# A change to a kernel

A Trainium2 kernel in Tile. Each change is traced through the code before it is run; then its result is given, and at the end why.

## The inputs

From the reference program:

~~~python
D_MODEL = 1024
BATCH = 1
SEQ = 2048
DEPTH = 1
CONV_CH = D_MODEL
CONV_K = 3
GMLP_CH = D_MODEL
GMLP_GROUPS = 8
GMLP_GROUP_CH = GMLP_CH // GMLP_GROUPS
CHUNK = 128
MEM_LEN = 256
XA_HEADS = 4
XA_HEAD_DIM = D_MODEL // XA_HEADS
XA_WIDTH = XA_HEADS * XA_HEAD_DIM
N_BRANCH = 3
W_IN_SIZES = (CONV_CH, CONV_CH, CONV_CH, GMLP_CH, GMLP_CH, XA_WIDTH, N_BRANCH * D_MODEL)
W_IN_COLS = sum(W_IN_SIZES)
W_IN_SPLITS = tuple(int(s) for s in np.cumsum(W_IN_SIZES)[:-1])
N_EXPERTS = 32
TOP_K = 4
D_FF = D_MODEL
SWIGLU_LIMIT = 7.0
SWIGLU_ALPHA = 1.702
LN_EPS = 1e-5
DEEPNORM_ALPHA = (2 * DEPTH) ** 0.25
DEEPNORM_BETA = (8 * DEPTH) ** -0.25
kernel_name = "hybrid_conv_gmlp_xattn_moe_deepnorm"
_first_inputs = setup_inputs
_narrow_inputs = setup_inputs
~~~

The reference program's inputs, by name, type and shape:

~~~text
x: float32 [1, 2048, 1024]
mem: float32 [1, 256, 1024]
w_in: float32 [1, 1024, 9216]
b_gate: float32 [1, 3072]
conv_w: float32 [1, 3, 1024]
gmlp_ws: float32 [1, 8, 128, 128]
gmlp_b: float32 [1, 8, 128]
gmlp_ln_g: float32 [1, 1024]
gmlp_ln_b: float32 [1, 1024]
mem_ln_g: float32 [1, 1024]
mem_ln_b: float32 [1, 1024]
w_kv: float32 [1, 1024, 2048]
w_conv_proj: float32 [1, 1024, 1024]
w_gmlp_proj: float32 [1, 1024, 1024]
w_xa_proj: float32 [1, 1024, 1024]
w_out: float32 [1, 1024, 1024]
ln1_g: float32 [1, 1024]
ln1_b: float32 [1, 1024]
w_router: float32 [1, 1024, 32]
b_router: float32 [1, 32]
w_gate_up: float32 [1, 32, 1024, 2048]
b_gate_up: float32 [1, 32, 2048]
w_down: float32 [1, 32, 1024, 1024]
b_down: float32 [1, 32, 1024]
ln2_g: float32 [1, 1024]
ln2_b: float32 [1, 1024]
~~~

## The kernel

This version passes the check below. Parts that the changes do not touch are left out, as marked.

~~~python
from contextlib import ExitStack
import concourse.bass as bass
import concourse.tile as tile
from concourse import mybir
from concourse.bass import ds
from concourse.masks import make_identity
from concourse._compat import with_exitstack
F32 = mybir.dt.float32
F32R = mybir.dt.float32r
BF16 = mybir.dt.bfloat16
I32 = mybir.dt.int32
U32 = mybir.dt.uint32
# ... lines 13 to 15 left out
PSUM = bass.MemoryType.PSUM
P = 128
D = 1024
KT = D // P
SEQ = 2048
TC = 512
NCHUNK = SEQ // TC
# ... lines 23 to 28 left out
UC = 256
NU = D // UC
# ... lines 31 to 33 left out
DUMMY = P
NROW = SEQ + DUMMY
LW = 32
LU = SEQ // P + 1
LSH = 12
NBLK = SEQ * TOPK // P + NE
CAPS = (552, 532, 476, 460, 416, 372, 344, 332, 324, 308, 304, 300, 288, 284, 272, 260,
        216, 212, 208, 196, 188, 188, 184, 176, 176, 160, 112, 104, 96, 80, 64, 52)
HALF = NE // 2
ORDER = tuple(r for i in range(HALF) for r in (NE - 1 - i, i))
COL_CB, COL_CC, COL_CH, COL_GU, COL_GV, COL_Q, COL_G = (i * D for i in range(7))
class Kern:
    def __init__(self, ctx, tc, a, out, dbg=None):
        self.ctx, self.tc, self.nc, self.a, self.out, self.dbg = ctx, tc, tc.nc, a, out, dbg or {}
        self.items = []
        self.bg = []
        self.scat = None
    def split(self, hi, lo, src):
# ... lines 52 to 58 stand in the diff
            self.nc.sync.dma_start(raw, src.rearrange("(k p) c -> p k c", p=P))
        return raw
    def half_unit(self):
        i, self.nhalf = self.nhalf, (self.nhalf + 1) % self.whalves
        wp, tag, bufs = (self.wp, "", 3) if i < 3 else (self.wp2, "2", self.whalves - 3)
        hi = wp.tile([P, KT // 2, UC], F32R, tag="whi" + tag, name="whi", bufs=bufs)
        lo = wp.tile([P, KT // 2, UC], F32R, tag="wlo" + tag, name="wlo", bufs=bufs)
        return hi, lo
    def split_half(self, raw, q):
        hi, lo = self.half_unit()
        self.split(hi, lo, raw[:, q * 4 : q * 4 + 4, :])
        return hi, lo
    def item(self, src, pe, epi=None, split=None):
        self.items.append((src, pe, epi, split or self.split_half))
    def run_items(self):
        items, self.items = self.items, []
        n = len(items)
        raws, parts = {}, {}
        wi = [i for i in range(n) if items[i][0] is not None]
        nl = ns = 0
        def load(upto):
            nonlocal nl
            while nl < min(upto, len(wi)):
                raws[wi[nl]] = self.load_unit(items[wi[nl]][0])
                nl += 1
# ... lines 84 to 102 stand in the diff
                self.bg.pop(0)()
            if items[i][2] is not None:
                items[i][2](ps)
    def mm_ch(self, parts, xh, xl, n, name="mm"):
        ps = self.pp.tile([P, 2, 512], F32, tag="mm", name=name)
        te = self.nc.tensor
        for q in range(2):
            hi, lo = parts[q]
            for ct in range(2):
                cs = slice(ct * P, ct * P + P)
                for k in range(4):
# ... lines 114 to 117 left out
                    te.matmul(o, hi[:, k, cs], xh[:, kk, :], start=first, stop=False)
                    te.matmul(o, hi[:, k, cs], xl[:, kk, :], start=False, stop=False)
                    te.matmul(o, lo[:, k, cs], xh[:, kk, :], start=False, stop=last)
        return ps
    def mm_tok(self, parts, xh, xl, name="mt"):
        ps = self.pp.tile([P, TT, UC], F32, tag="mm", name=name)
        te = self.nc.tensor
        for q in range(2):
            hi, lo = parts[q]
            for t in range(TT):
                tsl = slice(t * P, t * P + P)
# ... lines 129 to 137 left out
    def rstd(self, pool, v, n, name):
        ve = self.nc.vector
        hv = pool.tile([P, n], F32, tag=f"hv{n}", name="hv_" + name, bufs=2)
        ve.tensor_scalar(hv, v, EPS, None, ALU.add)
# ... lines 142 to 144 left out
        ve.tensor_scalar(y.bitcast(I32), s.bitcast(I32), -1.0, float(0x5F3759DF), ALU.mult, ALU.add)
        ve.tensor_scalar(hv, hv, -0.5, None, ALU.mult)
        for _ in range(3):
            ve.tensor_tensor(s, y, y, ALU.mult)
            ve.tensor_tensor(s, s, hv, ALU.mult)
            ve.scalar_tensor_tensor(y, s, 1.5, y, ALU.add, ALU.mult)
        return y
    def ln_stats(self, pool, x, mv, name):
        ve = self.nc.vector
# ... lines 154 to 157 left out
    def ln_affine(self, x, mean, rs, g, b):
        ve = self.nc.vector
        ve.scalar_tensor_tensor(x, x, mean, g, ALU.subtract, ALU.mult)
        ve.scalar_tensor_tensor(x, x, rs, b, ALU.mult, ALU.add)
# ... lines 162 to 165 left out
        self.bgate = cp.tile([P, 3 * KT], F32, name="bgate")
        self.convw = cp.tile([P, 3, KT], F32, name="convw")
        self.gam = cp.tile([P, KT], F32, name="gam")
        self.bet = cp.tile([P, KT], F32, name="bet")
        for j in range(3):
            nc.gpsimd.dma_start(self.convw[:, j, :], a["conv_w"][0, j].rearrange("(k p) -> p k", p=P), allow_slow_non_contiguous=True)
        nc.gpsimd.dma_start(self.bgate, a["b_gate"][0].rearrange("(k p) -> p k", p=P), allow_slow_non_contiguous=True)
        nc.gpsimd.dma_start(self.gam, a["gmlp_ln_g"][0].rearrange("(k p) -> p k", p=P), allow_slow_non_contiguous=True)
        nc.gpsimd.dma_start(self.bet, a["gmlp_ln_b"][0].rearrange("(k p) -> p k", p=P), allow_slow_non_contiguous=True)
# ... lines 175 to 181 stand in the diff
        self.ident = self.cp.tile([P, P], F32, name="ident")
# ... lines 183 to 188 stand in the diff
            self.pp = c2.enter_context(tc.tile_pool(name="pp", bufs=3, space=PSUM))
            self.pt = c2.enter_context(tc.tile_pool(name="pt", bufs=2, space=PSUM))
            self.wst = pa.tile([P, 2, KT, P], F32R, name="wst")
            self.b2 = pa.tile([P, KT, P], F32, name="b2")
            self.halo = pa.tile([P, KT, 2], F32, name="halo")
            self.bst = pa.tile([3 * NE, D], F32R, name="bst")
            self.gtt = pa.tile([3 * NE, TC], F32R, name="gtt")
            self.wr = pa.tile([P, KT, 2, NE], F32R, name="wr")
            self.brt = pa.tile([P, NE], F32, name="brt")
# ... lines 198 to 207 left out
            while self.bg:
                self.bg.pop(0)()
        with ExitStack() as c3:
            self.moe(c3)
# ... lines 212 to 217 left out
    def tr_psum(self, name):
        return self.pt.tile([P, 512], F32, tag="tr", name=name)
    def load_x(self, c):
        self.xm = self.pa.tile([P, TT, D], F32, tag="big", name="xm")
        for t in range(TT):
            row = c * TC + t * P
            self.nc.gpsimd.dma_start(self.xm[:, t, :], self.a["x"][0, row : row + P, :])
    def x_transpose(self, k):
        pt = self.tr_psum("xT")
        for t in range(TT):
            self.nc.tensor.transpose(pt[:, t * P : t * P + P], self.xm[:, t, k * P : k * P + P], self.ident)
        self.split(self.xh[:, k, :], self.xl[:, k, :], pt)
    def setup_tasks(self):
        nc, a, pa = self.nc, self.a, self.pa
        te, ve, se, gp = nc.tensor, nc.vector, nc.scalar, nc.gpsimd
        S = {}
        def load_mem():
            S["m"] = pa.tile([P, TT, D], F32, tag="Bh", name="mr")
            gp.dma_start(S["m"][:, 0:2, :], a["mem"][0].rearrange("(t p) d -> p t d", p=P))
# ... lines 237 to 244 left out
        def mem_tr():
            mt = pa.tile([P, 2, KT, MEM], F32R, tag="M", name="memT")
            self.mth, self.mtl = mt[:, 0], mt[:, 1]
            for k in range(0, KT, 2):
                pt = self.tr_psum("mT")
                for j in range(2):
                    for t in range(2):
                        te.transpose(pt[:, j * MEM + t * P : j * MEM + t * P + P], S["m"][:, t, (k + j) * P : (k + j) * P + P], self.ident)
                self.split(self.mth[:, k : k + 2, :], self.mtl[:, k : k + 2, :], pt.rearrange("p (j m) -> p j m", j=2))
# ... lines 254 to 256 left out
        def load_ws():
            S["w"] = pa.tile([P, KT, P], F32, tag="t4", name="wsr", bufs=2)
            gp.dma_start(S["w"], a["gmlp_ws"][0].rearrange("g t s -> t g s"))
            gp.affine_select(S["w"], S["w"], [[0, KT], [-1, P]], ALU.is_ge, 0.0, base=0, channel_multiplier=1)
            wrt = S["wr"] = pa.tile([P, KT, NE], F32, tag="u", name="wrt", bufs=1)
            gp.dma_start(wrt, a["w_router"][0].rearrange("(k p) e -> p k e", p=P))
            self.bcast_row(self.brt, a["b_router"][0])
        def ws_tr():
            self.split(self.wr[:, :, 0, :], self.wr[:, :, 1, :], S["wr"])
            S["f"] = pa.tile([P, KT, P], F32, tag="t4", name="wsf", bufs=2)
            for g in range(0, KT, 4):
                pt = self.tr_psum("wsT")
                for j in range(4):
                    te.transpose(pt[:, j * P : j * P + P], S["w"][:, g + j, :], self.ident)
                se.activation(S["f"][:, g : g + 4, :], pt.rearrange("p (g t) -> p g t", g=4), AF.Copy)
            self.split(self.wst[:, 0], self.wst[:, 1], S["f"])
            S["gb"] = pa.tile([P, KT, P], F32, tag="acc", name="gb")
            gp.dma_start(S["gb"], a["gmlp_b"][0].rearrange("g t -> (g t)").partition_broadcast(P))
        def ws_sum():
            ones = pa.tile([P, P], F32, tag="u", name="ones", bufs=1)
            ve.memset(ones, 1.0)
            for g in range(0, KT, 4):
                pr = self.tr_psum("rs")
                te.matmul(pr, ones, S["f"][:, g : g + 4, :].rearrange("p g t -> p (g t)"), start=True, stop=True)
                for j in range(4):
                    ve.scalar_tensor_tensor(self.b2[:, g + j, :], pr[:, j * P : j * P + P], self.bet[:, g + j : g + j + 1], S["gb"][:, g + j, :], ALU.mult, ALU.add)
        def load_bias():
            bd = S["bd"] = pa.tile([3 * NE, D], F32, tag="t4", name="bd", bufs=2)
            for i in range(3):
                gp.dma_start(bd[i * NE : i * NE + NE, :], a["b_down"][0])
        def bias():
            bd = S["bd"]
            se.activation(self.bst, bd, AF.Copy)
            mid = slice(NE, 2 * NE)
            bl = pa.tile([3 * NE, D], F32, tag="t4", name="bl", bufs=2)
# ... lines 292 to 294 left out
    def setup_items(self):
        nc, a, pa = self.nc, self.a, self.pa
        te, se = nc.tensor, nc.scalar
# ... lines 298 to 302 left out
        for which in range(2):
            for j in range(NU):
                c0 = which * D + j * UC
                self.item(a["w_kv"][0][:, c0 : c0 + UC], lambda w: self.mm_ch(w, self.mth, self.mtl, MEM), kv_epi(which, j))
        wq = {}
        def q_tr(h):
            def pe(raws):
                raw = raws[0]
                t = wq[h] = pa.tile([P, 2, 2, D], F32R, tag=("big", "M")[h % 2], name="wqT")
                for d in range(2):
                    for c4 in range(2):
                        pt = self.tr_psum("wqT")
                        for j in range(4):
                            te.transpose(pt[:, j * P : j * P + P], raw[:, c4 * 4 + j, d * P : d * P + P], self.ident)
                        cs = slice(c4 * 512, c4 * 512 + 512)
                        self.split(t[:, 0, d, cs], t[:, 1, d, cs], pt)
# ... lines 319 to 321 left out
        def q_mm(h):
            t = wq.pop(h)
            for c4 in range(2):
                stage = pa.tile([P, 4, HD], F32, tag="t4", name="mstage", bufs=2)
                for c2 in range(2):
                    ps = self.pp.tile([P, 2, 512], F32, tag="mm", name="mq")
                    for j in range(2):
                        c = c4 * 4 + c2 * 2 + j
                        o = ps[:, j, :HD]
                        cs = slice(c * P, c * P + P)
                        for d in range(2):
                            kk = 2 * h + d
                            te.matmul(o, t[:, 0, d, cs], self.kth[:, kk, :], start=d == 0, stop=False)
                            te.matmul(o, t[:, 0, d, cs], self.ktl[:, kk, :], start=False, stop=False)
                            te.matmul(o, t[:, 1, d, cs], self.kth[:, kk, :], start=False, stop=d == 1)
                    se.activation(stage[:, c2 * 2 : c2 * 2 + 2, :], ps[:, :, :HD], AF.Copy, scale=HD ** -0.5)
                nc.gpsimd.dma_start(self.md[c4 * 512 : c4 * 512 + 512, h * HD : h * HD + HD].rearrange("(k p) c -> p k c", p=P), stage)
        for h in range(HEADS):
            self.item(a["w_in"][0][:, COL_Q + h * HD : COL_Q + h * HD + HD], q_tr(h), None, split=lambda raw, q: raw)
        def v_pe(j):
            def pe(parts):
                for h2 in range(2):
                    stage = pa.tile([P, 4, UC], F32, tag="t4", name="vstage", bufs=2)
                    hi, lo = parts[h2]
                    for hh in range(2):
                        h = 2 * h2 + hh
                        ps = self.pp.tile([P, 2, 512], F32, tag="mm", name="mvv")
                        for mt in range(2):
                            o = ps[:, mt, :UC]
                            ms = slice(mt * P, mt * P + P)
# ... lines 352 to 357 left out
                        se.activation(stage[:, 2 * hh : 2 * hh + 2, :], ps[:, :, :UC], AF.Copy)
                    nc.gpsimd.dma_start(self.vd[h2 * 512 : h2 * 512 + 512, j * UC : j * UC + UC].rearrange("(k p) c -> p k c", p=P), stage)
# ... lines 360 to 362 left out
        for j in range(NU):
            self.item(a["w_xa_proj"][0][:, j * UC : j * UC + UC], v_pe(j))
    def routing_init(self):
        nc, tc, cp = self.nc, self.tc, self.cp
        gp, ve = nc.gpsimd, nc.vector
        self.lists = tc.dram_tile([NE * P * LW, 2], I32, name="lists")
        pa = self.pa
        lt = pa.tile([P, NE // 2, LU, 2], I32, tag="t4", name="lt", bufs=2)
        gp.memset(lt, 0.0)
        gp.iota(lt[:, :, :, 0], [[0, NE // 2], [0, LU]], base=SEQ, channel_multiplier=1)
        lv = self.lists.rearrange("(e p t) w -> p e (t w)", e=NE, p=P)
        for h in range(2):
            gp.dma_start(lv[:, h * NE // 2 : (h + 1) * NE // 2, : 2 * LU], lt.rearrange("p e t w -> p e (t w)"))
# ... lines 376 to 382 stand in the diff
        self.ones_b = cp.tile([P, P], BF16, name="ones_b")
        ve.memset(self.ones_b, 1.0)
        gp.affine_select(self.lower, self.ones_b, [[1, P]], ALU.is_gt, 0.0, base=0, channel_multiplier=-1)
        self.pad = cp.tile([P, 1], F32, name="pad")
        self.cum = cp.tile([P, NE], F32, name="cum")
        ve.memset(self.cum, 0.0)
    def router(self, t, th, tl):
        nc = self.nc
        te, ve = nc.tensor, nc.vector
# ... lines 392 to 401 left out
        ve.tensor_tensor(lg, ps[:, :NE], self.brt, ALU.add)
        ve.tensor_tensor(lg, ps[:, NE : 2 * NE], lg, ALU.add)
# ... lines 404 to 406 left out
        ve = self.nc.vector
# ... lines 408 to 411 left out
    def route_tasks(self, c, ts):
        nc, sm = self.nc, self.sm
        te, ve, se, gp = nc.tensor, nc.vector, nc.scalar, nc.gpsimd
        n, t0 = len(ts), ts[0]
        sl = slice(t0, t0 + n)
        S = {}
        def choose():
            gt = S["gt"] = sm.tile([P, n, TOPK], F32, tag="gt", name="gt")
            ve.tensor_tensor(gt, self.v8[:, sl, :TOPK], self.v8[:, sl, 0:1].to_broadcast([P, n, TOPK]), ALU.subtract)
            se.activation(gt, gt, AF.Exp)
# ... lines 422 to 431 left out
            ve.tensor_reduce(sel, eq.rearrange("p t k e -> p t e k"), AX.X, ALU.add)
            ve.tensor_copy(selb, sel.rearrange("p t e -> p (t e)"))
            for t in range(n):
                ve.tensor_copy(cumb[:, t * NE : t * NE + NE], self.cum)
                ve.tensor_tensor(self.cum, self.cum, sel[:, t, :], ALU.add)
        def place():
            eq, gt = S["eq"], S["gt"]
            ps = self.tr_psum("pos")
# ... lines 440 to 447 left out
            ve.tensor_reduce(pf, pq, AX.X, ALU.add)
# ... lines 449 to 455 left out
            ve.tensor_reduce(sg, gt, AX.X, ALU.add)
# ... lines 457 to 459 left out
            gp.iota(ent[:, :, :, 0], [[P, n], [0, TOPK]], base=c * TC + t0 * P, channel_multiplier=1)
            for t in range(n):
                for k in range(TOPK):
                    gp.memset(self.pad, 0.0)
                    i = gp.indirect_dma_start(
                        out=self.lists[:], out_offset=bass.IndirectOffsetOnAxis(ap=dst[:, t, k : k + 1], axis=0),
                        in_=ent[:, t, k, :], in_offset=None)
                    if self.scat is not None:
# ... lines 468 to 475 left out
            ve.tensor_reduce(g, pq.rearrange("p t k e -> p t e k"), AX.X, ALU.add)
            se.activation(gs[:, :, 0, :].bitcast(F32R), g, AF.Copy)
            ve.tensor_copy(gs[:, :, 1, :], gs[:, :, 0, :])
            ve.tensor_tensor(gs[:, :, 2, :], g, gs[:, :, 0, :], ALU.subtract)
        def spread():
            gs = S["gs"]
            pt = self.tr_psum("gT")
            for t in range(n):
                te.transpose(pt[: 3 * NE, t * P : t * P + P], gs[:, t].rearrange("p h e -> p (h e)"), self.ident)
            se.activation(self.gtt[:, t0 * P : (t0 + n) * P], pt[: 3 * NE, : n * P], AF.Copy)
        return [choose, place, spread]
    def yacc_init(self, c, t, r):
        nc = self.nc
        for q in range(2):
            ps = self.tr_psum("gb")
            nc.tensor.matmul(ps, self.gtt[:, t * P : t * P + P], self.bst[:, q * 512 : q * 512 + 512], start=True, stop=True)
# ... lines 492 to 498 stand in the diff
        cp = self.cp
        cb = sm.tile([P, NE], BF16, tag="cb", name="cb")
        ve.tensor_copy(cb, self.cum)
        ps = self.tr_psum("cnt")
        te.matmul(ps[:, :NE], self.ones_b, cb, start=True, stop=True)
        cnt = cp.tile([P, NE], F32, name="cnt")
        ve.tensor_copy(cnt, ps[:, :NE])
        key = cp.tile([P, NE], F32, name="key")
        ve.tensor_scalar(key, cnt, float(NE), None, ALU.mult)
# ... lines 508 to 511 left out
        ve.tensor_reduce(col[:, 0:1], tmp, AX.X, ALU.add)
        ve.tensor_tensor(tmp, cnt[:NE, :], self.ident[:NE, :NE], ALU.mult)
        ve.tensor_reduce(col[:, 1:2], tmp, AX.X, ALU.add)
        ve.tensor_scalar(tmp, key[:NE, :], col[:, 0:1], None, ALU.is_gt)
        ve.tensor_reduce(col[:, 2:3], tmp, AX.X, ALU.add)
        onehot = cp.tile([NE, NE], F32, name="onehot")
        ve.tensor_scalar(onehot, self.iota_e[:NE, :], col[:, 2:3], None, ALU.is_equal)
        lhs = cp.tile([NE, NE], F32, name="rlhs")
        ve.memset(lhs, 0.0)
        gp.iota(lhs[:, 0:1], [[0, 1]], base=0, channel_multiplier=1, allow_small_or_imprecise_dtypes=True)
        self.iota_c = lhs[:, 0:1]
        pe = self.tr_psum("eid")
        te.matmul(pe[:NE, :NE], lhs, onehot, start=True, stop=True)
        self.eid = cp.tile([1, NE], I32, name="eid")
# ... lines 526 to 540 stand in the diff
            if i == 0:
                e.fetch()
                for t in range(e.T):
# ... lines 544 to 560 stand in the diff
        caps = cp.tile([NE, NE], F32, name="caps")
        for r in range(NE):
            gp.memset(caps[:, r : r + 1], float(CAPS[r]))
        v = cp.tile([NE, 8], F32, name="ov")
        vi = cp.tile([NE, 2], I32, name="ovi")
        vb = cp.tile([NE, 2], BF16, name="ovb")
        cap, over, base, top, off = (v[:, i : i + 1] for i in range(5))
        ve.tensor_tensor(caps, caps, self.onehot, ALU.mult)
        ve.tensor_reduce(cap, caps, AX.X, ALU.add)
        ve.tensor_tensor(over, self.rcol[:, 1:2], cap, ALU.subtract)
        ve.tensor_scalar(over, over, 0.0, float(P - 1), ALU.max, ALU.add)
# ... lines 572 to 579 left out
        ve.tensor_tensor(top, base, over, ALU.add)
        ve.tensor_scalar(off, base, float(-P), None, ALU.mult)
        ve.tensor_tensor(off, off, cap, ALU.add)
        blk = cp.tile([NE, NBLK], F32, name="blk")
        gp.iota(blk, [[1, NBLK]], base=0, channel_multiplier=0, allow_small_or_imprecise_dtypes=True)
# ... lines 585 to 588 left out
        ve.tensor_scalar(mk[:, 1, :], blk, float(P), off, ALU.mult, ALU.add)
# ... lines 590 to 593 left out
        pt = self.tr_psum("ovt")
        te.matmul(pt[:, : 3 * NBLK], ones, mk.rearrange("e a b -> e (a b)"), start=True, stop=True)
        self.tabs = cp.tile([P, NBLK], F32, name="tabs")
        self.tabe = cp.tile([P, NBLK], I32, name="tabe")
        ve.tensor_copy(self.tabs, pt[:, NBLK : 2 * NBLK])
        ve.tensor_copy(self.tabe, pt[:, 2 * NBLK : 3 * NBLK])
        tot = cp.tile([1, 2], F32, name="tot")
        toti = cp.tile([1, 1], I32, name="toti")
        ve.tensor_reduce(tot[:, 0:1], pt[0:1, :NBLK], AX.X, ALU.add)
        ve.tensor_copy(toti, tot[:, 0:1])
        self.iota_p = cp.tile([P, 1], F32, name="iota_p")
# ... lines 605 to 632 stand in the diff
                e.gate_epi(ps, j)
            elif kind == "u":
                e.up_epi(ps, j)
            else:
                e.down_epi(ps, j)
        self.item((e, kind, j), pe, epi)
    def final(self, c4):
        nc, a = self.nc, self.a
        ve, se, gp = nc.vector, nc.scalar, nc.gpsimd
        pf = c4.enter_context(self.tc.tile_pool(name="pf", bufs=1))
        g = pf.tile([P, D], F32, name="ln2g")
        b = pf.tile([P, D], F32, name="ln2b")
        self.bcast_row(g, a["ln2_g"][0])
        self.bcast_row(b, a["ln2_b"][0])
# ... lines 647 to 653 stand in the diff
            rs = self.rstd(pf, mv[:, :, 1], G, "2")
            nm = pf.tile([P, G], F32, tag="nm", name="nm", bufs=2)
            ve.scalar_tensor_tensor(nm, mv[:, :, 0], -1.0, rs, ALU.mult, ALU.mult)
            for t in range(G):
                se.activation(y[:, t, :], y[:, t, :], AF.Identity, bias=nm[:, t : t + 1], scale=rs[:, t : t + 1])
                ve.tensor_tensor(y[:, t, :], y[:, t, :], g, ALU.mult)
                gp.tensor_tensor(y[:, t, :], y[:, t, :], b, ALU.add)
                row = (t0 + t) * P
                nc.scalar.dma_start(self.out[0, row : row + P, :], y[:, t, :])
class Chunk:
    def __init__(self, k, c):
        self.k, self.c = k, c
    def wcol(self, base, j):
        return self.k.a["w_in"][0][:, base + j * UC : base + j * UC + UC]
# ... lines 668 to 671 left out
    def emit(self, nxt):
        k, c = self.k, self.c
        a = k.a
        last = nxt is None
        if c == 0:
            early, late = k.setup_tasks()
            k.bg += early
# ... lines 679 to 681 left out
        for j in range(1, NU):
            for w in ("cc", "ch", "cb"):
                self.conv_item(w, j)
        if c == 0:
            k.item(None, lambda w: k.bg.extend(late))
            k.setup_items()
        for j in range(NU):
            k.item(self.wcol(COL_GV, j), self.zt, self.gv_epi(j))
        self.projections(0, a["w_conv_proj"][0], "y", range(NU))
        for j in range(NU):
# ... lines 692 to 694 left out
        self.projections(1, a["w_gmlp_proj"][0], "gm", range(NU))
        self.projections(2, k.vd, "pr", range(NU - 2))
        self.gate_item(2, NU - 2)
        self.gate_item(2, NU - 1)
        if not last:
            self.proj_item(2, k.vd, "pr", NU - 2, lambda: nxt.transposes(range(0, KT // 2)))
            self.proj_item(2, k.vd, "pr", NU - 1, lambda: nxt.transposes(range(KT // 2, KT)))
            nxt.conv_item("cc", 0)
            nxt.conv_item("ch", 0)
            for j in range(NU):
                k.item(a["w_out"][0][:, j * UC : j * UC + UC], lambda w: k.mm_tok(w, *self.mg), self.out_epi(j))
        else:
            self.wo = [None] * NU
            self.proj_item(2, k.vd, "pr", NU - 2)
            self.wo_item(0)
            self.wo_item(1)
            self.proj_item(2, k.vd, "pr", NU - 1)
# ... lines 712 to 723 left out
    def ch_epi(self, j):
        k, pa, ve, se = self.k, self.k.pa, self.k.nc.vector, self.k.nc.scalar
        def epi(ps):
            self.acc = pa.tile([P, 2, TC], F32, tag="acc", name="acc")
            for ct in range(2):
# ... lines 729 to 734 left out
                se.activation(acc, u[:, 2:], AF.Copy, scale=k.convw[:, 2, kk : kk + 1])
                ve.scalar_tensor_tensor(acc, u[:, 1 : TC + 1], k.convw[:, 1, kk : kk + 1], acc, ALU.mult, ALU.add)
                ve.scalar_tensor_tensor(acc, u[:, 0:TC], k.convw[:, 0, kk : kk + 1], acc, ALU.mult, ALU.add)
        return epi
    def cb_epi(self, j):
        k, ve = self.k, self.k.nc.vector
# ... lines 741 to 749 left out
    def gv_epi(self, j):
        k = self.k
        def epi(ps):
            if j == 0:
                self.gv = k.pa.tile([P, TT, D], F32, tag="big", name="gv")
            k.nc.scalar.activation(self.gv[:, :, j * UC : j * UC + UC], ps, AF.Gelu_apprx_tanh)
            if j == NU - 1:
                k.bg += [lambda t=t: self.gv_ln(t) for t in range(TT)]
        return epi
    def gv_ln(self, t):
        k, ve = self.k, self.k.nc.vector
# ... lines 761 to 768 left out
    def gate_item(self, b, j):
        self.k.item(self.wcol(COL_G + b * D, j), self.zx, self.gate_epi(b, j))
    def proj_item(self, b, w, src, j, extra=None):
# ... lines 772 to 777 left out
        k.item(w[:, j * UC : j * UC + UC], pe, self.proj_epi(b, j))
# ... lines 779 to 795 left out
    def proj_epi(self, b, j):
        k, ve = self.k, self.k.nc.vector
        def epi(ps):
# ... lines 799 to 803 left out
            for ct in range(2):
# ... lines 805 to 809 left out
                else:
                    ve.tensor_tensor(g, ps[:, ct, :], g, ALU.mult)
                    ve.tensor_tensor(m, m, g, ALU.add)
                if b == 2:
                    k.split(self.mg[0][:, kk, :], self.mg[1][:, kk, :], m)
            if b == 2 and j == NU - 1:
                self.r = k.pa.tile([P, TT, D], F32, tag="M", name="r")
                k.nc.gpsimd.dma_start(self.r, k.a["x"][0, self.c * TC : self.c * TC + TC].rearrange("(t p) d -> p t d", p=P))
                self.lw = k.pa.tile([P, 2, D], F32, tag="big", name="lw")
# ... lines 819 to 821 left out
    def gu_pe(self, j):
        k, te = self.k, self.k.nc.tensor
        def pe(w):
            ps = self.zx(w)
            fs = []
            for ct in range(2):
                g = 2 * j + ct
                f = k.tr_psum("f")
                gs = slice((g % 4) * P, (g % 4) * P + P)
# ... lines 831 to 836 left out
                fs.append(f)
            return ps, fs
        return pe
    def gu_epi(self, j):
        k, ve, se = self.k, self.k.nc.vector, self.k.nc.scalar
        def epi(r):
# ... lines 843 to 846 left out
            se.activation(gs, ps, AF.Gelu_apprx_tanh)
            for ct in range(2):
                kk = 2 * j + ct
                t = k.pa.tile([P, TT, P], F32, tag="u", name="ft", bufs=1)
                ve.scalar_tensor_tensor(
                    t, fs[ct].rearrange("p (n t) -> p n t", n=TT), k.gam[:, kk : kk + 1],
                    k.b2[:, kk : kk + 1, :].to_broadcast([P, TT, P]), ALU.mult, ALU.add)
# ... lines 854 to 857 left out
    def sc_epi(self, h):
        k, ve, se = self.k, self.k.nc.vector, self.k.nc.scalar
        def epi(ps):
            if h == 0:
                self.p = k.pa.tile([P, TT, D], F32, tag="big", name="probs")
# ... lines 863 to 865 left out
            for t in range(TT):
                se.activation(self.p[:, t, h * HD : h * HD + HD], ps[:, t, :], AF.Exp, bias=nm[:, t : t + 1], accum_out=sm[:, t : t + 1])
# ... lines 868 to 871 left out
            k.bg.append(lambda: self.p_tr(h))
        return epi
    def p_tr(self, h):
# ... lines 875 to 877 left out
        for mt in range(2):
            kk = 2 * h + mt
            pt = k.tr_psum("pT")
            for t in range(TT):
                k.nc.tensor.transpose(pt[:, t * P : t * P + P], self.p[:, t, kk * P : kk * P + P], k.ident)
            k.split(self.pr[0][:, kk, :], self.pr[1][:, kk, :], pt)
# ... lines 884 to 889 left out
    def out_epi(self, j):
        k, ve = self.k, self.k.nc.vector
        def epi(ps):
            r = self.r[:, :, j * UC : j * UC + UC]
            ve.scalar_tensor_tensor(r, r, ALPHA, ps, ALU.mult, ALU.add)
            if j == NU - 1:
# ... lines 896 to 900 left out
                for t in range(TT + 1):
                    k.bg.append(lambda t=t: norm(t))
                    if t < TT:
                        k.bg.append(lambda t=t: self.x1_tr(t))
                k.bg += k.route_tasks(self.c, range(TT))
                for h in range(2):
                    k.bg.append(lambda h=h: [k.yacc_init(self.c, t, self.r) for t in (2 * h, 2 * h + 1)])
        return epi
    def wo_item(self, j):
        k = self.k
        def split(raw, q):
# ... lines 912 to 918 left out
            else:
                self.x1s = k.slot("B")
                hi, lo = (p[:, : KT // 2, UC:] for p in self.x1s)
            k.split(hi, lo, raw[:, q * 4 : q * 4 + 4, :])
            self.wo[j] = self.wo[j] or []
            self.wo[j].append((hi, lo))
            return hi, lo
        k.item(k.a["w_out"][0][:, j * UC : j * UC + UC], lambda w: None, None, split=split)
    def last_pe(self, t):
        k, te = self.k, self.k.nc.tensor
        def pe(_):
            ps = k.pp.tile([P, NU, UC], F32, tag="mm", name="lo")
            xh, xl = self.mg
            tsl = slice(t * P, t * P + P)
            for q in range(2):
                for j in range(NU):
# ... lines 935 to 950 left out
    def last_epi(self, t):
        k, ve = self.k, self.k.nc.vector
        def epi(ps):
            r = self.r[:, t, :]
            ve.scalar_tensor_tensor(r, r, ALPHA, ps.rearrange("p j c -> p (j c)"), ALU.mult, ALU.add)
# ... lines 956 to 971 left out
    def ln1(self, t):
# ... lines 973 to 978 left out
        row = self.c * TC + t * P
        k.nc.gpsimd.dma_start(k.x1d[row : row + P, :], x)
    def x1_tr(self, t):
# ... lines 982 to 984 left out
            if not last:
                self.x1s = k.slot("B")
            self.x1t = {}
        x = self.r[:, t, :]
        i = t % 2 if last else t
        h, l = self.x1t[t] = tuple(p[:, :, i * P : i * P + P] for p in self.x1s)
        for kk in range(0, KT, 4):
            pt = k.tr_psum("x1T")
            for j in range(4):
# ... lines 994 to 1000 stand in the diff
        self.T = -(-C // P)
        self.m = C - (self.T - 1) * P
        self.half = self.m <= P // 2
        self.F = (self.T - 1) * P if self.half else C
        self.mw = self.m if self.T == 1 else max(self.m, 97)
        self.FW = self.F if self.half else (self.T - 1) * P + self.mw
        self.two = C < 256
# ... lines 1008 to 1013 stand in the diff
        self.biases()
        self.lst = k.sm.tile([P, SEQ // P, 2], I32, tag="lst", name="lst", bufs=3)
        src = k.lists.rearrange("(e p t) w -> e p (t w)", e=NE, p=P)[ds(self.reg, 1), :, : 2 * (LU - 1)]
        nc.sync.dma_start(self.lst.rearrange("p t w -> p (t w)"), src.rearrange("a p x -> (a p) x"))
    def biases(self):
# ... lines 1019 to 1025 stand in the diff
        k, nc = self.k, self.k.nc
        ve = nc.vector
        self.reg = nc.sync.value_load(k.tabe[0:1, ds(i, 1)], min_val=0, max_val=NE - 1)
        self.biases()
        dst = k.sm.tile([P, 1], I32, tag="odst", name="odst")
        pi = k.sm.tile([P, 1], I32, tag="opi", name="opi")
        ph = k.sm.tile([P, 1], I32, tag="oph", name="oph")
        st = k.sm.tile([P, 1], F32, tag="ost", name="ost")
        ve.tensor_copy(st, k.tabs[:, ds(i, 1)])
        ve.tensor_copy(dst, k.tabe[:, ds(i, 1)])
        ve.tensor_tensor(st, st, k.iota_p, ALU.add)
# ... lines 1037 to 1039 left out
        self.lst = k.sm.tile([P, 1, 2], I32, tag="olst", name="olst")
        nc.gpsimd.indirect_dma_start(
            out=self.lst[:, 0, :], out_offset=None, in_=k.lists[:],
            in_offset=bass.IndirectOffsetOnAxis(ap=dst[:], axis=0))
    def src(self, kind, j):
        a = self.k.a
        if kind == "d":
            w = a["w_down"][0][ds(self.reg, 1), :, j * UC : j * UC + UC]
        else:
            c0 = (kind == "u") * D + j * UC
            w = a["w_gate_up"][0][ds(self.reg, 1), :, c0 : c0 + UC]
# ... lines 1051 to 1053 left out
    def gather(self, t):
        k, nc = self.k, self.k.nc
        m = self.rows(t)
        xg = self.xg[t] = k.px.tile([P, D], F32, tag="xg", name="xg", bufs=2)
        nc.gpsimd.indirect_dma_start(
            out=xg[:m, :], out_offset=None, in_=k.x1d[:],
            in_offset=bass.IndirectOffsetOnAxis(ap=self.lst[:m, t, 0:1], axis=0))
    def prep(self, t):
        k, nc = self.k, self.k.nc
        m = self.rows(t)
        xg = self.xg.pop(t)
        for h in range(0, KT, 4):
            pt = k.tr_psum("xsT").rearrange("p (j t) -> p j t", j=4)
            for j in range(4):
                nc.tensor.transpose(pt[:, j, :m], xg[:m, (h + j) * P : (h + j) * P + P], k.ident[:m, :m])
            cs = slice(t * P, t * P + m)
            k.split(self.xs[:, h : h + 4, 0, cs], self.xs[:, h : h + 4, 1, cs], pt[:, :, :m])
    def up(self, parts, kind, j):
        k, te = self.k, self.k.nc.tensor
        C, xs = self.C, self.xs
        pss = [k.pp.tile([P, 2, 512], F32, tag="mm", name="up") for _ in self.sub]
        for q in range(2):
            hi, lo = parts[q]
            for (s0, s1), ps in zip(self.sub, pss):
                for ct in range(2):
                    cs = slice(ct * P, ct * P + P)
                    for kk in range(4):
                        kg = q * 4 + kk
                        first, last = kg == 0, kg == KT - 1
                        if self.two:
                            o = ps[:, ct, : 2 * C]
                            xv = xs[:, kg, :, :].rearrange("p h c -> p (h c)")
                            te.matmul(o, hi[:, kk, cs], xv, start=first, stop=False)
                            te.matmul(ps[:, ct, :C], lo[:, kk, cs], xs[:, kg, 0, :], start=False, stop=last)
                        else:
                            o = ps[:, ct, : s1 - s0]
                            te.matmul(o, hi[:, kk, cs], xs[:, kg, 0, s0:s1], start=first, stop=False)
                            te.matmul(o, hi[:, kk, cs], xs[:, kg, 1, s0:s1], start=False, stop=False)
                            te.matmul(o, lo[:, kk, cs], xs[:, kg, 0, s0:s1], start=False, stop=last)
        return pss
    def biased(self, t, ps, ct, b, hi_lim, lo_lim, n):
        ve, se = self.k.nc.vector, self.k.nc.scalar
        C = self.C
        if self.two:
            se.activation(t, ps[:, ct, C : 2 * C], AF.Identity, bias=b)
            ve.tensor_tensor(t, ps[:, ct, :C], t, ALU.add)
            if lo_lim is None:
# ... lines 1101 to 1103 left out
        else:
            ve.tensor_scalar(t, ps[:, ct, :n], b, hi_lim, ALU.add, ALU.min)
    def gate_epi(self, pss, j):
        k, se = self.k, self.k.nc.scalar
        X2 = k.px.tile([P, 2, self.C], F32, tag="X", name="X")
        self.X = []
        for (s0, s1), ps in zip(self.sub, pss):
            n = s1 - s0
            X = X2[:, :, s0:s1]
            for ct in range(2):
                b = self.bgu[:, 2 * j + ct : 2 * j + ct + 1]
                self.biased(X[:, ct, :n], ps, ct, b, LIMIT, None, n)
            se.activation(X[:, :, :n], X[:, :, :n], AF.Gelu_apprx_sigmoid)
            self.X.append(X)
    def up_epi(self, pss, j):
        k, ve = self.k, self.k.nc.vector
        if j == 0:
            n = KT * 2 * self.FW
            flat = k.px.tile([P, n + self.half * KT * P], F32R, tag="act" + self.cls, name="act")
# ... lines 1123 to 1129 left out
        for (s0, s1), ps, X in zip(self.sub, pss, self.X):
            n = s1 - s0
            for ct in range(2):
                kk = 2 * j + ct
                b = self.bgu[:, KT + kk : KT + kk + 1]
                t = k.px.tile([P, 512], F32, tag="ut", name="ut", bufs=2)
# ... lines 1136 to 1147 left out
    def down(self, parts, j):
        k, te = self.k, self.k.nc.tensor
        T = self.T
        pss = [k.pp.tile([P, 4, UC], F32, tag="mm", name="dn") for _ in range(-(-T // 4))]
        for q in range(2):
            hi, lo = parts[q]
            for t in range(T):
                ps = pss[t // 4]
                half = self.half and t == T - 1
                m = self.mw if t == T - 1 else P
                for kk in range(4):
                    kg = q * 4 + kk
                    first = kg == 0 and t % 2 == 0
                    last = kg == KT - 1 and (t % 2 == 1 or t == T - 1)
# ... lines 1162 to 1165 left out
                        te.matmul(o, av, lo[:, kk, :], start=False, stop=last)
                    else:
                        o = ps[:m, t % 4, :]
                        ah, al = (self.act[:, kg, h, t * P : t * P + m] for h in range(2))
                        te.matmul(o, ah, hi[:, kk, :], start=first, stop=False)
                        te.matmul(o, ah, lo[:, kk, :], start=False, stop=False)
                        te.matmul(o, al, hi[:, kk, :], start=False, stop=last)
        return pss
    def down_epi(self, pss, j):
# ... lines 1175 to 1183 stand in the diff
            g = self.lst[:m, t, 1:2].bitcast(F32)
            y = self.yr[:m, t, cs]
            if self.half and t == T - 1:
                lo = k.px.tile([P // 2, UC], F32, tag="ut", name="dlo", bufs=2)
                ve.tensor_copy(lo[:m, :], ps[P // 2 : P // 2 + m, t % 4, :])
                ve.tensor_tensor(lo[:m, :], ps[:m, t % 4, :], lo[:m, :], ALU.add)
# ... lines 1190 to 1200 stand in the diff
    k = Kern(ctx, tc, a, out, dbg)
    with tc.manual_schedule():
        k.phase_a()
_INS = [
    "x", "mem", "w_in", "b_gate", "conv_w", "gmlp_ws", "gmlp_b", "gmlp_ln_g", "gmlp_ln_b", "mem_ln_g", "mem_ln_b",
    "w_kv", "w_conv_proj", "w_gmlp_proj", "w_xa_proj", "w_out", "ln1_g", "ln1_b", "w_router", "b_router",
    "w_gate_up", "b_gate_up", "w_down", "b_down", "ln2_g", "ln2_b",
]
def kernel(**inputs):
# ... lines 1210 to 1214 left out
    for name in _INS:
        arr = _np.ascontiguousarray(inputs[name])
        arrays[f"in_{name}"] = arr
        args[name] = nc.dram_tensor(f"in_{name}", arr.shape, mybir.dt.from_np(arr.dtype), kind="ExternalInput").ap()
    out = nc.dram_tensor("out", (1, SEQ, D), F32, kind="ExternalOutput").ap()
# ... lines 1220 to 1223 left out
~~~

## The check

Each version is built for the chip and then run in the instruction-level simulator with its race detector on. The run must end, and the outputs must be finite and agree with the reference within bounds. A version can fail by a data race, a semaphore race, a deadlock, NaN or inf, wrong values, a read of memory that it has not written, or a refusal by the build. The simulator fills memory that was never written with NaN and refuses most reads of bytes that still belong to an earlier tile. Tile gives a tile its slot at its first write; tiles of one tag take their slots in the order in which the code first writes them, while other ready work may be reordered; a deadlock over slots is found when the kernel is built.

## Change 1, to the kernel above

~~~diff
--- before.py
+++ after.py
@@ -52,7 +52,9 @@
         self.nc.scalar.activation(hi, src, AF.Copy)
         self.nc.vector.tensor_tensor(lo, src, hi.bitcast(F32), ALU.subtract)
     def load_unit(self, src):
-        raw = self.wp.tile([P, KT, UC], F32, tag="raw", name="raw", bufs=2)
+        i, self.nraw = self.nraw, (self.nraw + 1) % self.wraws
+        wp, tag, bufs = (self.wp, "", 2) if i < 2 else (self.wp2, "2", self.wraws - 2)
+        raw = wp.tile([P, KT, UC], F32, tag="raw" + tag, name="raw", bufs=bufs)
         if isinstance(src, tuple):
             self.nc.sync.dma_start(raw, src[0].src(*src[1:]))
         else:
@@ -84,19 +86,20 @@
         def split(upto):
             nonlocal ns
             while ns < min(upto, 2 * len(wi)):
+                load(ns // 2 + self.wraws)
                 i = wi[ns // 2]
                 parts.setdefault(i, []).append(items[i][3](raws[i], ns % 2))
                 if ns % 2:
                     raws.pop(i)
                 ns += 1
-        load(2)
+        load(self.wraws)
         split(2)
         done = 0
         for i in range(n):
             if items[i][0] is not None:
                 done += 1
                 split(2 * done + self.whalves - 3)
-                load(ns // 2 + 2)
+                load(ns // 2 + self.wraws)
                 split(2 * done + max(2, self.whalves - 2))
             ps = items[i][1](parts.pop(i, None))
             if self.bg:
@@ -175,7 +178,7 @@
     def phase_a(self):
         nc, tc, a = self.nc, self.tc, self.a
         self.x1d = tc.dram_tile([NROW, D], F32, name="x1d")
-        self.yacc = tc.dram_tile([NROW, D], F32, name="yacc")
+        self.yacc = [tc.dram_tile([NROW, D // 2], F32, name=f"yacc{h}") for h in range(2)]
         self.md = tc.dram_tile([D, D], F32, name="md")
         self.vd = tc.dram_tile([D, D], F32, name="vd")
         self.cp = self.ctx.enter_context(tc.tile_pool(name="const", bufs=1))
@@ -183,6 +186,7 @@
         make_identity(nc, self.ident)
         self.wp = self.ctx.enter_context(tc.tile_pool(name="wp", bufs=1))
         self.whalves, self.nhalf = 3, 0
+        self.wraws, self.nraw = 2, 0
         with ExitStack() as c2:
             self.pa = pa = c2.enter_context(tc.tile_pool(name="pa", bufs=1))
             self.sm = c2.enter_context(tc.tile_pool(name="sm", bufs=1))
@@ -376,7 +380,8 @@
         z = pa.tile([P, D], F32, tag="acc", name="z")
         gp.memset(z, 0.0)
         gp.dma_start(self.x1d[SEQ:NROW, :], z)
-        gp.dma_start(self.yacc[SEQ:NROW, :], z)
+        for h in range(2):
+            gp.dma_start(self.yacc[h][SEQ:NROW, :], z[:, : D // 2])
         self.iota_e = cp.tile([P, NE], F32, name="iota_e")
         gp.iota(self.iota_e, [[1, NE]], base=0, channel_multiplier=0, allow_small_or_imprecise_dtypes=True)
         self.lower = cp.tile([P, P], BF16, name="lower")
@@ -492,7 +497,8 @@
             x = r[:, t, q * 512 : q * 512 + 512]
             nc.vector.scalar_tensor_tensor(x, x, ALPHA, ps, ALU.mult, ALU.add)
         row = c * TC + t * P
-        nc.gpsimd.dma_start(self.yacc[row : row + P, :], r[:, t, :])
+        for h in range(2):
+            nc.gpsimd.dma_start(self.yacc[h][row : row + P, :], r[:, t, h * 512 : h * 512 + 512])
     def rank(self):
         nc, sm = self.nc, self.sm
         te, ve, se, gp = nc.tensor, nc.vector, nc.scalar, nc.gpsimd
@@ -526,15 +532,18 @@
         ve.tensor_copy(self.eid, pe[0:1, :NE])
         self.rcol, self.onehot = col, onehot
     def moe(self, c3):
-        nc, tc, a = self.nc, self.tc, self.a
-        te, ve, se, gp = nc.tensor, nc.vector, nc.scalar, nc.gpsimd
+        tc = self.tc
         self.sm = c3.enter_context(tc.tile_pool(name="sm2", bufs=1))
+        self.pp = c3.enter_context(tc.tile_pool(name="pp2", bufs=3, space=PSUM))
+        self.pt = c3.enter_context(tc.tile_pool(name="pt2", bufs=2, space=PSUM))
         self.px = c3.enter_context(tc.tile_pool(name="px", bufs=1))
         self.wp2 = c3.enter_context(tc.tile_pool(name="wp2", bufs=1))
-        self.whalves, self.nhalf = 5, 0
-        self.pp = c3.enter_context(tc.tile_pool(name="pp2", bufs=3, space=PSUM))
-        self.pt = c3.enter_context(tc.tile_pool(name="pt2", bufs=2, space=PSUM))
-        exps = [Expert(self, i, r) for i, r in enumerate(ORDER)]
+        self.whalves, self.nhalf = 7, 0
+        self.wraws, self.nraw = 2, 0
+        self.experts()
+        self.overflow()
+    def experts(self):
+        exps = [Expert(self, r) for r in ORDER]
         for i, e in enumerate(exps):
             prev = exps[i - 1] if i else None
             nxt = exps[i + 1] if i + 1 < len(exps) else None
@@ -544,17 +553,15 @@
                     e.gather(t)
                 for t in range(e.T):
                     e.prep(t)
-            for j in range(NU):
-                self.eitem(e, "g", j, nxt)
-                self.eitem(e, "u", j, nxt)
-                if prev is not None:
-                    self.eitem(prev, "d", j, nxt)
+            steps = [(x, kind, j) for j in range(NU) for x, kind in ((e, "g"), (e, "u"), (prev, "d")) if x is not None]
+            todo = nxt.schedule(len(steps)) if nxt is not None else {}
+            for n, (x, kind, j) in enumerate(steps):
+                self.eitem(x, kind, j, todo.get(n, ()))
         for j in range(NU):
-            self.eitem(exps[-1], "d", j, None)
+            self.eitem(exps[-1], "d", j)
         self.run_items()
         while self.bg:
             self.bg.pop(0)()
-        self.overflow()
     def overflow(self):
         nc, tc, cp = self.nc, self.tc, self.sm
         te, ve, se, gp = nc.tensor, nc.vector, nc.scalar, nc.gpsimd
@@ -605,28 +612,25 @@
         gp.iota(self.iota_p, [[0, 1]], base=0, channel_multiplier=1, allow_small_or_imprecise_dtypes=True)
         n = nc.values_load(toti[0:1, 0:1], min_val=0, max_val=NBLK)
         with tc.For_i(0, n, 1) as i:
-            e = Expert(self, 1, None)
+            e = Expert(self, None)
             e.xs = self.px.tile([P, KT, 2, P], F32R, tag="xsb", name="xs")
             e.xg = {}
             e.fetch_block(i)
             e.gather(0)
             e.prep(0)
             for j in range(NU):
-                self.eitem(e, "g", j, None)
-                self.eitem(e, "u", j, None)
+                self.eitem(e, "g", j)
+                self.eitem(e, "u", j)
             for j in range(NU):
-                self.eitem(e, "d", j, None)
+                self.eitem(e, "d", j)
             self.run_items()
-    def eitem(self, e, kind, j, nxt):
+    def eitem(self, e, kind, j, todo=()):
         def pe(w):
-            if kind == "g" and nxt is not None:
-                if j == 0:
-                    nxt.fetch()
+            for after, f in todo:
+                if after:
+                    self.bg.append(f)
                 else:
-                    n = -(-nxt.T // 3)
-                    for t in range((j - 1) * n, min(j * n, nxt.T)):
-                        nxt.gather(t)
-                        self.bg.append(lambda t=t: nxt.prep(t))
+                    f()
             return e.down(w, j) if kind == "d" else e.up(w, kind, j)
         def epi(ps):
             if kind == "g":
@@ -647,7 +651,8 @@
         G = 2
         for t0 in range(0, SEQ // P, G):
             y = pf.tile([P, G, D], F32, tag="y", name="y", bufs=4)
-            nc.sync.dma_start(y, self.yacc[t0 * P : (t0 + G) * P, :].rearrange("(t p) d -> p t d", p=P))
+            for h in range(2):
+                nc.sync.dma_start(y[:, :, h * 512 : h * 512 + 512], self.yacc[h][t0 * P : (t0 + G) * P, :].rearrange("(t p) d -> p t d", p=P))
             mv = pf.tile([P, G, 2], F32, tag="mv", name="mv", bufs=2)
             for t in range(G):
                 self.ln_stats(pf, y[:, t, :], mv[:, t, :], "2")
@@ -994,7 +999,7 @@
                 k.nc.tensor.transpose(pt[:, j * P : j * P + P], x[:, (kk + j) * P : (kk + j) * P + P], k.ident)
             k.split(h[:, kk : kk + 4, :], l[:, kk : kk + 4, :], pt.rearrange("p (j t) -> p j t", j=4))
 class Expert:
-    def __init__(self, k, pos, r):
+    def __init__(self, k, r):
         self.k, self.r = k, r
         self.cls = "a" if r is not None and r < HALF else "b"
         C = self.C = P if r is None else CAPS[r]
@@ -1008,6 +1013,15 @@
         n = 1 if C <= 512 else 2
         h = -(-C // n // 4) * 4
         self.sub = [(i * h, min(C, i * h + h)) for i in range(n)]
+    def schedule(self, n):
+        todo = {i: [] for i in range(n)}
+        todo[0].append((False, self.fetch))
+        for t in range(self.T):
+            g = min(1 + 2 * t, n - 4 + t // 2)
+            p = min(4 + 2 * t, n - 1)
+            todo[g].append((False, lambda t=t: self.gather(t)))
+            todo[p].append((True, lambda t=t: self.prep(t)))
+        return todo
     def fetch(self):
         k, nc, a = self.k, self.k.nc, self.k.a
         self.reg = nc.sync.value_load(k.eid[0:1, self.r : self.r + 1], min_val=0, max_val=NE - 1)
@@ -1019,7 +1033,7 @@
         k, nc, a = self.k, self.k.nc, self.k.a
         self.bgu = k.sm.tile([P, 2 * KT], F32, tag="bgu", name="bgu", bufs=3)
         nc.sync.dma_start(self.bgu, a["b_gate_up"][0][ds(self.reg, 1), :].rearrange("a (k p) -> p (a k)", p=P), allow_slow_non_contiguous=True)
-        nc.vector.tensor_scalar(self.bgu[:, KT:], self.bgu[:, KT:], 1.0, None, ALU.add)
+        nc.gpsimd.tensor_scalar(self.bgu[:, KT:], self.bgu[:, KT:], 1.0, None, ALU.add)
         self.xs = k.px.tile([P, KT, 2, self.C], F32R, tag="xs" + self.cls, name="xs")
         self.xg = {}
     def fetch_block(self, i):
@@ -1175,9 +1189,9 @@
         k, nc = self.k, self.k.nc
         ve, se, gp = nc.vector, nc.scalar, nc.gpsimd
         T = self.T
-        if j == 0:
-            self.yr = k.px.tile([P, T, D], F32, tag="yr" + self.cls, name="yr")
-        cs = slice(j * UC, j * UC + UC)
+        if j % 2 == 0:
+            self.yr = k.px.tile([P, T, D // 2], F32, tag="yr" + self.cls, name="yr")
+        cs = slice(j % 2 * UC, j % 2 * UC + UC)
         for t in range(T):
             ps = pss[t // 4]
             m = self.rows(t)
@@ -1190,11 +1204,11 @@
                 se.activation(y, lo[:m, :], AF.Copy, scale=g)
             else:
                 se.activation(y, ps[:m, t % 4, :], AF.Copy, scale=g)
-        if j == NU - 1:
+        if j % 2:
             for t in range(T):
                 m = self.rows(t)
                 gp.indirect_dma_start(
-                    out=k.yacc[:], out_offset=bass.IndirectOffsetOnAxis(ap=self.lst[:m, t, 0:1], axis=0),
+                    out=k.yacc[j // 2][:], out_offset=bass.IndirectOffsetOnAxis(ap=self.lst[:m, t, 0:1], axis=0),
                     in_=self.yr[:m, t, :], in_offset=None, compute_op=ALU.add)
 @with_exitstack
 def tile_kernel(ctx: ExitStack, tc: tile.TileContext, a, out, dbg=None):
~~~

### Trace

1. The hunks in order.
 - `load_unit`: the raw slot comes from a ring `nraw` modulo `wraws`, with tag "raw" in `wp` or "raw2" in `wp2`.
 - `run_items`: `split` now calls `load` itself, and the constants 2 become `wraws`.
 - `phase_a`, `routing_init`, `yacc_init`, `final`: `yacc` becomes two DRAM tiles of 512 columns.
 - `moe`: PSUM pools are opened earlier, `whalves` goes 5 to 7 and `wraws` is 2. The work is divided into `experts` and `overflow`.
 - `experts`, `eitem`, `schedule`: fetch, gather and prep are spread over steps through `todo`. They touch tags "xg" (2 slots), "xsa" and "xsb", and the list `bg`.
 - `Expert.__init__` loses `pos`.
 - `biases`: the add of 1.0 moves to gpsimd.
 - `down_epi`: `yr` holds half the columns, with a scatter at each odd `j`.

2. Raw ring. Both settings of `wraws` are 2, so `i < 2` always holds: tag "raw", bufs 2, and `wp2` is never touched before it exists. In phase A (`whalves` 3), item `done` starts with ns = 2·done. It loads up to done+2 units, then splits to 2·done+2. The inner `load(ns // 2 + self.wraws)` asks for the same done+2, so the order there is unchanged.

3. Weight ring in the MoE. For done = 1, `split(6)` runs with inner loads of 3, 3, 4, 4, then `load(5)`, then `split(7)`. Halves 0 to 6 are live before the first matmul, in 3 slots of "whi" and 4 of "whi2", which makes seven. For done = 2, halves 7 and 8 take slots 0 and 1, which item 0 has already read. At each load the unsplit units are ns//2 and ns//2+1, two raw slots. This closes by the count. The last trip is bounded by `min(upto, 2 * len(wi))`.

4. Does a weight load read `self.reg` before `fetch` sets it? At item u the loads reach unit u+4. The first unit of `nxt` is therefore loaded at step n-4, which is 4 for n = 8 and 8 for n = 12. `todo[0].append((False, self.fetch))` runs in the step 0 `pe`, before either. The three slots of "lst" and "bgu" hold prev, current and next. The expert before prev finished its down steps in the previous block. Closed.

5. gpsimd bias add: fp32, both operands in SBUF, with an immediate. The Trainium skill's ban on GPSIMD in PSUM is not touched. Writer and readers name the same tile `bgu`, so the dependency is tracked. Closed.

6. The split of `yacc`: `z[:, : D // 2]` and `r[:, t, h * 512 : h * 512 + 512]` each match 512 columns. In `down_epi`, j = 0,1 fill columns 0:512 of `yr` and scatter into `yacc[0]`; j = 2,3 go to `yacc[1]`. `final` reads the same halves back. The single "yr" slot per class is written anew at j = 2, after the scatter emitted at j = 1. Closed.

7. Space. `wp2` gains two halves of hi and lo: 2 × 2 × 4 × 256 × 4 = 16384 bytes. `yr` loses 5 × 512 × 4 = 10240 bytes in class a (CAPS[0] = 552, T = 5) and 2 × 2048 = 4096 in class b (216, T = 2). Net growth is 2048 bytes. The total cannot be formed because the definition sites of several tiles are left out. PSUM is three 4 KiB tiles and two 2 KiB tiles, eight banks as before.

8. `schedule` at n = 12 with T = 5. Gathers fall at steps 1, 3, 5, 7, 9 (`min(1 + 2 * t, n - 4 + t // 2)` gives 9 for t = 4, against 10). Preps are queued at 4, 6, 8, 10, 11. Each step queues at most one, and `self.bg.pop(0)()` takes it in the same step after the `pe`. Gather 2 at step 5 follows prep 0 at step 4, so "xg" never needs a third slot. All five are emitted before the next block's step 0. This case closes.

9. `schedule` at n = 8. The first block has `prev` None, so `steps` has 4 × 2 = 8 entries. ORDER begins (31, 0, 30, 1, ...), so `nxt` there is rank 0: C = 552, T = 5, the largest expert.
 - Gathers: t0 min(1,4) = 1; t1 min(3,4) = 3; t2 min(5,5) = 5; t3 min(7,5) = 5; t4 min(9,6) = 6.
 - Preps from `min(4 + 2 * t, n - 1)`: 4, 6, 7, 7, 7.

10. Do the gathers deadlock? At step 5, gather 3 needs the "xg" slot of t1, whose prep comes at step 6. Gather 4 at step 6 needs the slot of t2, prepared at step 7. Gpsimd stalls, while the PE path to prep 1 uses sync loads, ACT and DVE splits and the gate and up epilogues. This first block has no down step and no scatter. The bias add was queued on gpsimd at step 0, ahead of these gathers. No cycle appears in the printed lines.

11. Are all five preps emitted before rank 0's first matmul? `bg` is empty on entry: phase A drains it with `while self.bg`. At step 4 prep 0 is queued and popped; at step 6, prep 1. At step 7 the `pe` queues prep 2, prep 3 and prep 4, but the loop has `if self.bg:` and one `pop(0)`, so only prep 2 runs. Item 8 is rank 0's ("g", 0): `ps = items[i][1](...)` calls `e.up` first, and prep 3 is popped only afterwards. Prep 4 follows item 9.

12. What does item 8 read? `self.sub` for C = 552 has n = 2 and h = 276, giving (0, 276) and (276, 552). `up` issues `te.matmul(o, hi[:, kk, cs], xs[:, kg, 0, s0:s1], ...)` for both ranges and every kg. Preps 0 to 2 wrote columns 0 to 383. Columns 384 to 511 belong to prep 3 and 512 to 551 to prep 4. This is the first tile of tag "xsa", so nothing earlier wrote those columns under it. Tile's tracking can order only a write issued earlier; the later preps become writes after the read. Item 9 still reads columns 512 to 551 unwritten.

13. Could other code fill these columns? The final drain of `bg` comes after all items, and `prep` for t = 3, 4 is called from nowhere else. The special prep loop under `if i == 0` serves only rank 31. The order is fixed by Python emission and does not depend on timing.

14. Overflow path: its `eitem` calls pass the empty default `todo`, and `Expert(self, None)` matches the new signature. It opens no new place.

15. Weighing. The ring arithmetic, split accumulator and gpsimd add close. The eight-step first block leaves two preps unissued when rank 0's gate matmuls read `xs`, certain on every schedule. The bytes are either never written (NaN fill) or left by an earlier tile of the closed phase A pools. The forecast is a refused or uninitialised read at that matmul. NaN downstream is the second possibility, and a slot deadlock from the early gathers a smaller one.

Verdict before the run: it reads memory that it has not written, or goes out of bounds (chance of passing: 4 in 100).

### Result

The version read memory that it had not written, or went out of bounds.

~~~text
RuntimeError: Attempt to read data for sbuf tensor xs_20212 (id: 1700) accessed memory that's potentially conflicting with
  - lw_19249 (line 823, id: 1617)
~~~

## Trying a fix

Step 11 found it, with step 12 naming the read: "xs_20212" (id 1700) is likely rank 0's `xs`, its columns from 384 still unprepared. "lw_19249" (line 823, id 1617) is the phase A tile whose bytes lie beneath. Each prep needs its own step before the block ends.

~~~diff
--- before.py
+++ after.py
@@ -1019,5 +1019,5 @@
         for t in range(self.T):
             g = min(1 + 2 * t, n - 4 + t // 2)
-            p = min(4 + 2 * t, n - 1)
+            p = min(4 + 2 * t, n - self.T + t)
             todo[g].append((False, lambda t=t: self.gather(t)))
             todo[p].append((True, lambda t=t: self.prep(t)))
~~~

For n = 8 and T = 5 the preps fall at 3, 4, 5, 6, 7, one pop each, after gathers at 1, 3, 5, 5, 6. Gathers 2, 3 and 4 follow preps 0, 1 and 2, so two "xg" slots suffice. With n = 12 the steps stay 4, 6, 8, 10, 11. No space is added. The remaining risk is a fault hidden later, in the split `yacc`, the overflow loop or `final`. Chance of passing: 87 in 100.

The patched version passed the check.

The run confirms that the printed fault is gone and that it hid no other fault that the check finds; it was not run on a chip. The patch cures the fault. "Each prep needs its own step" is stricter than the rule: `run_items` pops one callback per item, so each prep that is queued as a callback of its own needs a pop of its own before the block ends, and two may be queued at one step if a later item of the block has a free pop. It gives up some lead in the first block: gather 2 and prep 2 now share step 5.

## Why change 1 failed

The rule that decides the case is in `run_items`: one pop follows each item's `pe`, so what is still in `bg` when a block ends comes after the next block's first matmuls. Before the change, `eitem` queued one or two tiles at each of j = 1, 2 and 3, and the pops of items 2 to 6 issued all five.

A chip would be harmed too (not run): the matmuls precede the writing preps in program order and would multiply stale bytes.

The trace in hindsight. The forecast was right. The deciding steps 9, 11 and 12 hold when recounted. Step 15 left open whether the bytes were never written or came from an earlier tile; the message points to the latter.

The build got past the slot doubt of step 10, since the run reached this read, and the patched version passed with its own gather and prep order. Step 7 formed no SBUF total because definitions are left out, and the run shows the space was enough.

To carry over. When callbacks are rescheduled into a list drained one per item, count the entries waiting at each step against the pops left in the block, first of all in the shortest block and at a clamped last step. Check that all of them are issued before the first item that reads what they write.
